# A change to a kernel

A Trainium2 kernel in Tile. Each change is traced through the code before it is run; then its result is given, and at the end why.

## The inputs

From the reference program:

~~~python
D_MODEL = 1024
BATCH = 1
SEQ = 256
DEPTH = 1
NSA_HEADS = 8
NSA_GROUPS = 2
NSA_HPG = NSA_HEADS // NSA_GROUPS
HEAD_DIM = 64
NSA_DIM = NSA_HEADS * HEAD_DIM
NSA_KV_DIM = NSA_GROUPS * HEAD_DIM
CMP_BLOCK = 32
CMP_STRIDE = 16
CMP_HIDDEN = 256
SEL_BLOCK = 64
SEL_TOPN = 16
WINDOW = 512
Q_BLOCK = 128
SEL_Q_BLOCK = 32
FORCE_BONUS = 1.0e4
ATTN_SCALE = HEAD_DIM ** -0.5
RWKV_HEADS = 8
RWKV_HEAD_DIM = 64
RWKV_DIM = RWKV_HEADS * RWKV_HEAD_DIM
LORA_W = 64
LORA_A = 64
LORA_G = 128
RWKV_GN_EPS = 64e-5
N_BUCKETS = 32
MAX_DISTANCE = 128
PEER_HEADS = 8
N_KEYS = 128
N_EXPERTS = N_KEYS * N_KEYS
PEER_KEY_DIM = 128
PEER_HALF = PEER_KEY_DIM // 2
PEER_TOPK = 16
PEER_TOKEN_BLOCK = 128
ALPHA = (2.0 * DEPTH) ** 0.25
BETA = (8.0 * DEPTH) ** -0.25
LN_EPS = 1e-5
NEG = -1e30
RWKV_COLS = 3 * RWKV_DIM + LORA_W + LORA_A + LORA_G
IN_SIZES = (NSA_DIM,) + (NSA_KV_DIM,) * 6 + (3 * NSA_HEADS, RWKV_COLS, 2 * D_MODEL)
D_IN = int(sum(IN_SIZES))
~~~

The reference program's inputs, by name, type and shape:

~~~text
x: float32 [1, 256, 1024]
ln_in_g: float32 [1024]
ln_in_b: float32 [1024]
rel_bias: float32 [32, 8]
w_in: float32 [1, 1024, 5144]
token_mu: float32 [1, 1792]
cmp_pos: float32 [1, 2, 32, 64]
cmp_w1: float32 [1, 2, 2048, 256]
cmp_b1: float32 [1, 2, 256]
cmp_w2: float32 [1, 2, 256, 64]
cmp_b2: float32 [1, 2, 64]
rwkv_w0: float32 [1, 512]
rwkv_w2: float32 [1, 64, 512]
rwkv_a0: float32 [1, 512]
rwkv_a2: float32 [1, 64, 512]
rwkv_g2: float32 [1, 128, 512]
rwkv_k_k: float32 [1, 512]
rwkv_k_a: float32 [1, 512]
rwkv_r_k: float32 [1, 8, 64]
rwkv_lnx_g: float32 [1, 512]
rwkv_lnx_b: float32 [1, 512]
w_o_nsa: float32 [1, 512, 1024]
w_o_rwkv: float32 [1, 512, 1024]
w_out: float32 [1, 1024, 1024]
ln_mix_g: float32 [1, 1024]
ln_mix_b: float32 [1, 1024]
peer_w_query: float32 [1, 1024, 1024]
peer_sub_keys: float32 [1, 8, 2, 128, 64]
peer_u: float32 [1, 16384, 1024]
peer_v: float32 [1, 16384, 1024]
ln_ffn_g: float32 [1, 1024]
ln_ffn_b: float32 [1, 1024]
~~~

## The kernel

This version passes the check below.

~~~python
import math
from contextlib import ExitStack
import numpy as np
import concourse.bass as bass
import concourse.tile as tile
from concourse import mybir
from concourse._compat import with_exitstack
F32 = mybir.dt.float32
I32 = mybir.dt.int32
U32 = mybir.dt.uint32
AF = mybir.ActivationFunctionType
OP = mybir.AluOpType
AX = mybir.AxisListType
S, D, P = 256, 1024, 128
NT = S // P
KD = D // P
NP = 4
D_IN = 5144
ALPHA = 2.0 ** 0.25
LN_EPS = 1e-5
GN_EPS = 64e-5
NEG = -1e30
DEC = -math.exp(-0.5)
GC0 = 0.044715
GC1 = math.sqrt(2.0 / math.pi)
LEVELS = 7
NW, NG, NT2 = 3, 4, 4
C_LO, C_G, C_K, C_R, C_V, C_KC, C_VC, C_Q, C_KS, C_KW, C_MG = 0, 1, 2, 6, 10, 14, 15, 16, 20, 21, 22
N_CH = 38
PRM = ["w0", "a0", "k_k", "k_a", "lnx_g", "lnx_b", "r_k"]
CONST = [("ident", 128), ("flip", 128), ("bones", 128), ("lvl", LEVELS * 128), ("scan1", NP * 129),
         ("cm31", 1), ("gsel", 8), ("iota", 16)]
def _const_tables():
    c = {}
    c["ident"] = np.eye(P, dtype=np.float32)
    c["flip"] = c["ident"][::-1]
    c["bones"] = np.kron(np.eye(2), np.ones((64, 64))).astype(np.float32)
    i = np.arange(P)
    lv = np.zeros((P, LEVELS, P), np.float32)
    for l in range(LEVELS):
        b = i >> l
        lv[:, l, :] = ((b[:, None] >> 1) == (b[None, :] >> 1)) & (b[:, None] == b[None, :] + 1)
    c["lvl"] = lv.reshape(P, -1)
    s1 = np.ones((P, NP, 129), np.float32)
    s1[:, :, 0] = 0.0
    c["scan1"] = s1.reshape(P, -1)
    c["cm31"] = (i >= 31).astype(np.float32)[:, None]
    c["gsel"] = (i[:, None] // 16 == np.arange(8)[None, :]).astype(np.float32)
    c["iota"] = np.tile(np.arange(16, dtype=np.float32), (P, 1))
    return np.concatenate([c[n] for n, _ in CONST], 1)
def _buckets(d):
    d = np.maximum(d, 0)
    large = 16 + (np.log(np.maximum(d, 1).astype(np.float32) / np.float32(16))
                  / np.float32(math.log(128 / 16)) * np.float32(16)).astype(np.int32)
    return np.where(d < 16, d, np.minimum(large, 31))
def layout(inp):
    a = {k: np.asarray(v) for k, v in inp.items()}
    f = np.ascontiguousarray
    o = {}
    o["x"] = a["x"].reshape(S, D)
    w = a["w_in"][0]
    NSA0 = 512 + 6 * 128
    RW0 = NSA0 + 24
    MG0 = RW0 + 1792
    cols = []
    cols += [np.arange(RW0 + 1536, RW0 + 1664), np.arange(RW0 + 1664, RW0 + 1792)]
    for base in (512, 0, 1024):
        cols += [np.arange(RW0 + base + 128 * c, RW0 + base + 128 * (c + 1)) for c in range(4)]
    cols += [np.arange(512, 640), np.arange(640, 768)]
    cols += [np.concatenate([np.arange(64 * i, 64 * i + 64), np.arange(64 * (4 + i), 64 * (5 + i))])
             for i in range(4)]
    cols += [np.arange(768, 896), np.arange(1024, 1152)]
    cols += [np.arange(MG0 + 128 * c, MG0 + 128 * (c + 1)) for c in range(16)]
    cols = np.concatenate(cols)
    o["wa"] = f(w[:, cols].reshape(KD, P, N_CH // 2, 2, P).transpose(2, 1, 3, 0, 4))
    cb = np.concatenate([np.arange(896, 1024), np.arange(1152, 1280)])
    o["wb"] = f(w[:, cb].reshape(KD, P, 256).transpose(1, 0, 2))
    o["wg"] = f(w[:, NSA0:NSA0 + 24].reshape(KD, P, 24).transpose(1, 0, 2))
    mu = a["token_mu"][0]
    rm = np.concatenate([np.arange(1536, 1792), np.arange(512, 1024), np.arange(0, 512), np.arange(1024, 1536)])
    prm = [mu[rm].reshape(14, P).T]
    for n in PRM:
        prm.append(a["rwkv_" + n][0].reshape(4, P).T)
    prm.append(a["cmp_b2"][0][:, None, :].repeat(2, 1).reshape(2, P).T)
    o["prm"] = f(np.concatenate(prm, 1))
    o["lora"] = f(np.concatenate([a["rwkv_w2"][0], a["rwkv_a2"][0]], 0))
    o["g2"] = a["rwkv_g2"][0]
    o["pos"] = f(a["cmp_pos"][0].reshape(2, 16, P).transpose(2, 0, 1))
    o["cw1"] = f(a["cmp_w1"][0].reshape(2, 16, P, 256).transpose(2, 0, 1, 3).reshape(P, 4, 2048).transpose(1, 0, 2))
    o["cb1"] = f(a["cmp_b1"][0].reshape(1, 512))
    o["cw2"] = f(a["cmp_w2"][0].reshape(2, 2, P, 64).transpose(2, 0, 1, 3))
    o["cb2"] = f(a["cmp_b2"][0][1:2])
    o["rel_bias"] = a["rel_bias"]
    wn = a["w_o_nsa"][0].reshape(2, 4, 64, D).transpose(1, 0, 2, 3).reshape(4, P, D)
    wr = a["w_o_rwkv"][0].reshape(4, P, D)
    o["wo"] = f(np.concatenate([wn, wr], 0).transpose(1, 0, 2))
    o["wout"] = f(a["w_out"][0].reshape(KD, P, D).transpose(1, 0, 2))
    o["wq"] = f(a["peer_w_query"][0].reshape(KD, P, 8, P).transpose(1, 2, 0, 3))
    o["sk"] = f(a["peer_sub_keys"][0].transpose(1, 3, 0, 2).reshape(P, 8, P))
    o["uv"] = np.concatenate([a["peer_u"][0], a["peer_v"][0]], 1)
    o["ln"] = f(np.stack([a["ln_in_g"], a["ln_in_b"], a["ln_mix_g"][0], a["ln_mix_b"][0],
                          a["ln_ffn_g"][0], a["ln_ffn_b"][0]], 0))
    o["cst"] = _const_tables()
    s_, t_ = np.arange(P)[:, None], np.arange(P)[None, :]
    am = np.stack([s_ < t_, s_ <= t_], 1)
    o["amask"] = f(am.astype(np.int32))
    u = np.arange(512)
    d = 384 - u - 1
    oh = (np.arange(32)[:, None] == _buckets(d)[None, :]) & (d >= 0)[None, :]
    o["oh1"] = oh.astype(np.float32)
    o["neg1"] = np.tile(np.where(d >= 0, 0.0, NEG).astype(np.float32), (8, 1))
    n = np.arange(16)
    t = np.arange(S)
    dd = t[:, None] - (16 * n[None, :] + 31)
    ok = (dd >= 0) & (n < 15)[None, :]
    oc = (np.arange(32)[:, None, None] == _buckets(dd)[None]) & ok[None]
    o["oh2"] = f(oc.astype(np.float32).reshape(32, NT, P, 4, 4).transpose(4, 0, 1, 3, 2).reshape(P, NT, 4, P))
    ng = np.where(ok, 0.0, NEG).astype(np.float32).reshape(NT, P, 1, 16).transpose(1, 0, 2, 3)
    o["neg2"] = f(np.broadcast_to(ng, (P, NT, 8, 16)))
    return o
@with_exitstack
def body(ctx: ExitStack, tc: tile.TileContext, I: dict, out: bass.AP, dbg=None, mark=lambda n: None):
    nc = tc.nc
    V, A, G, T, SY = nc.vector, nc.scalar, nc.gpsimd, nc.tensor, nc.sync
    cp = ctx.enter_context(tc.tile_pool(name="const", bufs=1))
    sb = ctx.enter_context(tc.tile_pool(name="sb", bufs=1))
    bk = ctx.enter_context(tc.tile_pool(name="blk", bufs=1))
    ps = ctx.enter_context(tc.tile_pool(name="psum", bufs=1, space=bass.MemoryType.PSUM))
    dr = ctx.enter_context(tc.tile_pool(name="dram", bufs=1, space=bass.MemoryType.DRAM))
    PSB = {"A": 2, "B": 3, "C": 2, "D": 1}
    def psum(shape, name, tag="C"):
        return ps.tile(shape, F32, name=name, tag=tag, bufs=PSB[tag])
    def wblk(shape, name):
        return bk.tile(shape, F32, name=name, tag="w", bufs=NW)
    def gblk(shape, name):
        return bk.tile(shape, F32, name=name, tag="g", bufs=NG)
    def tmp(shape, name, bufs=2):
        return sb.tile(shape, F32, name=name, tag="t_" + name, bufs=bufs)
    def bcast(ap, shape):
        return ap.to_broadcast(shape)
    def t2(shape, name, dt=F32):
        return sb.tile(shape, dt, name=name, tag="t2", bufs=NT2)
    def rt(shape, name):
        return sb.tile(shape, F32, name=name, tag="r_" + name)
    xs = []
    for ti in range(NT):
        x = sb.tile([P, D], F32, name="x", tag="t4", bufs=2)
        SY.dma_start(x, I["x"][ti * P:(ti + 1) * P, :])
        xs.append(x)
    hT = gblk([P, KD, S], "hT")
    ncst = sum(n for _, n in CONST)
    cst = cp.tile([P, ncst], F32, name="cst")
    A.dma_start(cst, I["cst"])
    cs, off = {}, 0
    for n, w in CONST:
        cs[n] = cst[:, off:off + w]
        off += w
    ident, bones = cs["ident"], cs["bones"]
    def ln_params(i):
        t = wblk([P, 2, D], "lnp")
        A.dma_start(t, bass.AP(tensor=I["ln"].tensor, offset=I["ln"].offset + 2 * i * D,
                               ap=[[0, P], [D, 2], [1, D]]))
        return t
    lnp = ln_params(0)
    prm = cp.tile([P, 14 + 28 + 2], F32, name="prm")
    A.dma_start(prm, I["prm"])
    mu = prm[:, 0:14]
    pr = {n: prm[:, 14 + 4 * i:18 + 4 * i] for i, n in enumerate(PRM)}
    b2k = prm[:, 42:43]
    wa = {}
    def load_wa(j):
        t = wblk([P, 2, KD, P], "wa")
        SY.dma_start(t, I["wa"][j])
        wa[j] = t
    for j in range(N_CH // 2):
        load_wa(j)
    lora = cp.tile([P, 512], F32, name="lora")
    A.dma_start(lora, I["lora"])
    g2 = cp.tile([P, 512], F32, name="g2")
    A.dma_start(g2, I["g2"])
    wg = sb.tile([P, KD, 24], F32, name="wg", tag="wg")
    A.dma_start(wg, I["wg"])
    amask = cp.tile([P, 2, P], I32, name="amask")
    A.dma_start(amask, I["amask"])
    pos = cp.tile([P, 2, 16], F32, name="pos")
    A.dma_start(pos, I["pos"])
    cb1 = t2([32, 512], "cb1")
    A.dma_start(cb1, bass.AP(tensor=I["cb1"].tensor, offset=I["cb1"].offset, ap=[[0, 32], [1, 512]]))
    cw2 = cp.tile([P, 2, 2, 64], F32, name="cw2")
    A.dma_start(cw2, I["cw2"])
    cb2 = cp.tile([P, 64], F32, name="cb2")
    A.dma_start(cb2, bass.AP(tensor=I["cb2"].tensor, offset=I["cb2"].offset, ap=[[0, P], [1, 64]]))
    sk = cp.tile([P, 8, P], F32, name="sk")
    A.dma_start(sk, I["sk"])
    def rsqrt_small(o, v, eps):
        x = tmp([P, 1], "rsx")
        t = tmp([P, 1], "rst")
        V.tensor_scalar(x, v, eps, None, op0=OP.add)
        oi = o.bitcast(I32)
        V.tensor_scalar(oi, x.bitcast(I32), 1, None, op0=OP.logical_shift_right)
        V.tensor_scalar(oi, oi, -1.0, float(0x5F3759DF), op0=OP.mult, op1=OP.add)
        for _ in range(4):
            V.scalar_tensor_tensor(t, o, x, o, op0=OP.mult, op1=OP.mult)
            V.tensor_scalar(t, t, -0.5, 1.5, op0=OP.mult, op1=OP.add)
            V.tensor_mul(o, o, t)
    def layer_norm(xin, lp, o):
        st = tmp([P, 2, 6], "lnst")
        xv = xin.rearrange("p (c f) -> p c f", c=2)
        for c in range(2):
            V.bn_stats(st[:, c, :], xv[:, c, :])
        mv = tmp([P, 2], "lnmv")
        V.bn_aggr(mv, st)
        rs = tmp([P, 1], "lnrs")
        rsqrt_small(rs, mv[:, 1:2], LN_EPS)
        V.tensor_scalar(o, xin, mv[:, 0:1], rs, op0=OP.subtract, op1=OP.mult)
        V.tensor_mul(o, o, lp[:, 0, :])
        V.tensor_add(o, o, lp[:, 1, :])
    def copy(i, o, s):
        if i % 2:
            A.activation(o, s, AF.Copy)
        else:
            V.tensor_copy(o, s)
    def transpose_to(dst, src, n, name, tag="C"):
        for k0 in range(0, n, 4):
            m = min(4, n - k0)
            p = psum([P, 4, P], name, tag)
            for k in range(m):
                T.transpose(p[:, k, :], src(k0 + k), ident)
            copy(k0 // 4, dst[:, k0:k0 + m, :], p[:, :m, :])
    mark('ln_in')
    hs = []
    for ti in range(NT):
        h = sb.tile([P, D], F32, name=f"h{ti}", tag=f"h{ti}")
        layer_norm(xs[ti], lnp, h)
        hs.append(h)
        transpose_to(hT[:, :, ti * P:(ti + 1) * P], lambda k: h[:, k * P:(k + 1) * P], KD, "pt")
    if dbg:
        dbg("hT", hT)
    wb = gblk([P, KD, 256], "wb")
    A.dma_start(wb, I["wb"])
    cw1 = []
    for i in range(4):
        t = gblk([P, 8, 256], "cw1")
        A.dma_start(t, I["cw1"][i].rearrange("p (j n) -> p j n", n=256))
        cw1.append(t)
    def proj_pair(j):
        p = psum([P, 2, S], "pp", "A")
        for c in range(2):
            for k in range(KD):
                T.matmul(p[:, c, :], wa[j][:, c, k, :], hT[:, k, :], start=k == 0, stop=k == KD - 1)
        return p
    mark('proj_rw')
    LOG = sb.tile([P, 2, S], F32, name="LOG", tag="LOG")
    KRV = [[sb.tile([P, 4, P], F32, name=f"{n}{ti}", tag=f"{n}{ti}") for n in ("KT", "RT", "VT")]
           for ti in range(NT)]
    for j in range(7):
        p = proj_pair(j)
        z = sb.tile([P, 2, S + 1], F32, name="z", tag=f"r_Tm{j % 2}")
        V.memset(z[:, :, 0:1], 0.0)
        A.activation(z[:, :, 1:], p, AF.Copy)
        d = sb.tile([P, 2, S], F32, name="zd", tag=f"r_Mm{j % 2}")
        G.tensor_sub(d, z[:, :, 0:S], z[:, :, 1:])
        for c in range(2):
            m = mu[:, 2 * j + c:2 * j + c + 1]
            if j == 0:
                V.scalar_tensor_tensor(LOG[:, c, :], d[:, c, :], m, z[:, c, 1:], op0=OP.mult, op1=OP.add)
            else:
                for ti in range(NT):
                    o = KRV[ti][(j - 1) // 2][:, 2 * ((j - 1) % 2) + c, :]
                    V.scalar_tensor_tensor(o, d[:, c, ti * P:(ti + 1) * P], m, z[:, c, 1 + ti * P:1 + (ti + 1) * P],
                                           op0=OP.mult, op1=OP.add)
    if dbg:
        dbg("LOG", LOG)
    ASB = [cp.tile([P, 4, 2, 2, P], F32, name=f"ASB{g}") for g in range(2)]
    for g in range(2):
        G.memset(ASB[g].rearrange("p a b c d -> p (a b c d)"), 0.0)
    hp0 = cp.tile([P, 8], F32, name="hp0")
    V.tensor_scalar(hp0[:, 0:4], pr["w0"], 0.5, None, op0=OP.mult)
    V.tensor_scalar(hp0[:, 4:8], pr["a0"], 0.5, None, op0=OP.mult)
    def c4(ap, n=P):
        return bcast(ap[:, :, None], [P, 4, n])
    def rwkv(ti, st_prev):
        sl = slice(ti * P, (ti + 1) * P)
        K, R, Vt = KRV[ti]
        lo = tmp([P, P], "lo", 1)
        A.activation(lo[0:64], LOG[0:64, 0, sl], AF.Tanh)
        A.activation(lo[64:128], LOG[64:128, 0, sl], AF.Copy)
        pw = psum([P, 4, P], "pw", "B")
        pa = psum([P, 4, P], "pa", "B")
        for c in range(4):
            T.matmul(pw[:, c, :], lora[0:64, c * P:(c + 1) * P], lo[0:64], start=True, stop=True)
            T.matmul(pa[:, c, :], lora[64:128, c * P:(c + 1) * P], lo[64:128], start=True, stop=True)
        ld = rt([P, 4, 129], "ld")
        V.memset(ld[:, :, 0:1], 0.0)
        aa = rt([P, 4, P], "aa")
        for c in range(4):
            A.activation(ld[:, c, 1:], pw[:, c, :], AF.Tanh, bias=hp0[:, c:c + 1], scale=0.5)
            A.activation(aa[:, c, :], pa[:, c, :], AF.Tanh, bias=hp0[:, 4 + c:5 + c], scale=0.5)
        V.tensor_scalar(ld[:, :, 1:], ld[:, :, 1:], 0.5 * DEC, 0.5 * DEC, op0=OP.mult, op1=OP.add)
        V.tensor_scalar(aa, aa, 0.5, 0.5, op0=OP.mult, op1=OP.add)
        L = rt([P, 4, 129], "L")
        V.tensor_tensor_scan(L.rearrange("p a b -> p (a b)"), cs["scan1"], ld.rearrange("p a b -> p (a b)"), 0.0,
                             op0=OP.mult, op1=OP.add)
        Lm = tmp([P, 4, 1], "Lm", 1)
        V.tensor_copy(Lm, L[:, :, 64:65])
        eLm = tmp([P, 4, 1], "eLm", 2)
        A.activation(eLm, Lm, AF.Exp)
        V.tensor_sub(L, L, bcast(Lm, [P, 4, 129]))
        Ep = rt([P, 4, 129], "Ep")
        A.activation(Ep, L, AF.Exp)
        En = ld
        A.activation(En, L, AF.Exp, scale=-1.0)
        kx = rt([P, 4, P], "kx")
        V.tensor_mul(kx, K, c4(pr["k_k"]))
        sq = sb.tile([P, 4, P], F32, name="sq", tag="r_Usb")
        V.tensor_mul(sq, kx, kx)
        pn = psum([P, 4, P], "pn", "B")
        T.matmul(pn.rearrange("p a b -> p (a b)"), bones, sq.rearrange("p a b -> p (a b)"), start=True, stop=True)
        A.activation(sq, pn, AF.Sqrt)
        V.tensor_scalar(sq, sq, 1e-12, None, op0=OP.max)
        V.reciprocal(sq, sq)
        V.tensor_mul(kx, kx, sq)
        k2 = rt([P, 4, P], "k2")
        V.scalar_tensor_tensor(k2, aa, -1.0, c4(pr["k_a"]), op0=OP.add, op1=OP.mult)
        V.scalar_tensor_tensor(k2, k2, 1.0, K, op0=OP.add, op1=OP.mult)
        AR = sb.tile([P, 4, 2, P], F32, name="AR", tag="ab", bufs=2)
        V.scalar_tensor_tensor(AR[:, :, 0, :], kx, -1.0, Ep[:, :, 0:P], op0=OP.mult, op1=OP.mult)
        V.tensor_mul(AR[:, :, 1, :], R, Ep[:, :, 1:])
        BK = sb.tile([P, 2, 4, P], F32, name="BK", tag="ab", bufs=2)
        V.tensor_mul(aa, kx, aa)
        V.tensor_mul(BK[:, 0], aa, En[:, :, 1:])
        V.tensor_mul(BK[:, 1], k2, En[:, :, 1:])
        V.tensor_mul(k2, k2, R)
        V.tensor_mul(k2, k2, c4(pr["r_k"]))
        pbn = psum([P, 4, P], "pn", "B")
        T.matmul(pbn.rearrange("p a b -> p (a b)"), bones, k2.rearrange("p a b -> p (a b)"), start=True, stop=True)
        bon = L[:, :, 0:P]
        V.tensor_mul(bon, pbn, Vt)
        gs = tmp([P, P], "gs", 1)
        A.activation(gs, LOG[:, 1, sl], AF.Tanh, scale=0.5)
        V.tensor_scalar(gs, gs, 0.5, 0.5, op0=OP.mult, op1=OP.add)
        Vn = sb.tile([P, 4, P], F32, name="Vn", tag="r_aa")
        transpose_to(Vn, lambda c: Vt[:, c, :], 4, "pt", "B")
        if dbg and ti == 0:
            dbg("kk", kx); dbg("Ep", Ep); dbg("AR", AR); dbg("BK", BK); dbg("bon", bon)
        if ti:
            V.tensor_mul(st_prev, st_prev, bcast(eLm, [P, 4, 64]))
        Usb = rt([P, 8, 64], "Usb")
        y = kx
        for g in range(2):
            heads = [(2 * g + i // 2, i % 2) for i in range(4)]
            As = ASB[g]
            for i, (c, b) in enumerate(heads):
                r = slice(64 * b, 64 * b + 64)
                pA = psum([P, 2, 2, P], "pA", "B")
                for q in range(2):
                    T.matmul(pA[:, q].rearrange("p a b -> p (a b)"), BK[r, q, c, :],
                             AR[r, c].rearrange("p a b -> p (a b)"), start=True, stop=True)
                V.copy_predicated(As[:, i], bcast(amask[:, None], [P, 2, 2, P]), pA)
            Tm = rt([P, 4, P], f"Tm{g}")
            Mm = rt([P, 4, P], f"Mm{g}")
            Z = rt([P, 4, P], f"Z{g}")
            idb = bcast(ident[:, None, :], [P, 4, P])
            def lvl(l):
                return bcast(cs["lvl"][:, None, l * P:(l + 1) * P], [P, 4, P])
            pz = psum([P, 4, P], "pz", "B")
            for i in range(4):
                T.transpose(pz[:, i, :], As[:, i, 0, 0, :], ident)
            V.tensor_mul(Z, pz, lvl(0))
            V.tensor_add(Tm, Z, idb)
            pm = psum([P, 4, P], "pz", "B")
            for i in range(4):
                T.transpose(pm[:, i, :], Tm[:, i, :], ident)
            A.activation(Mm, pm, AF.Copy)
            for l in range(1, LEVELS):
                pz = psum([P, 4, P], "pz", "B")
                for i in range(4):
                    T.matmul(pz[:, i, :], As[:, i, 0, 0, :], Tm[:, i, :], start=True, stop=True)
                V.tensor_mul(Z, pz, lvl(l))
                if l < LEVELS - 1:
                    pt_ = psum([P, 4, P], "pz", "B")
                    for i in range(4):
                        T.matmul(pt_[:, i, :], Mm[:, i, :], Z[:, i, :], start=True, stop=True)
                    V.tensor_add(Tm, pt_, Tm)
                pm = psum([P, 4, P], "pz", "B")
                for i in range(4):
                    T.matmul(pm[:, i, :], Z[:, i, :], Mm[:, i, :], start=True, stop=True)
                V.tensor_add(Mm, pm, Mm)
            W = rt([P, 4, 64], "W")
            for b in range(2):
                pW = psum([P, 2, 64], "pW", "B")
                r = slice(64 * b, 64 * b + 64)
                for q in range(2):
                    c = 2 * g + q
                    T.matmul(pW[:, q, :], As[:, 2 * q + b, 1, 0, :], Vn[:, c, r], start=True, stop=ti == 0)
                    if ti:
                        T.matmul(pW[:, q, :], AR[r, c, 0, :], st_prev[r, c, :], start=False, stop=True)
                copy(g, W[:, b:4:2, :], pW)
            pU = psum([P, 4, 64], "pW", "B")
            for i in range(4):
                T.matmul(pU[:, i, :], Mm[:, i, :], W[:, i, :], start=True, stop=True)
            copy(g + 1, Usb[:, 4 * g:4 * g + 4, :], pU)
            pY = psum([P, 2, P], "pY", "B")
            for i, (c, b) in enumerate(heads):
                r = slice(64 * b, 64 * b + 64)
                T.matmul(pY[r, c - 2 * g, :], Usb[:, 4 * g + i, :], As[:, i, 0, 1, :], start=True, stop=False)
                T.matmul(pY[r, c - 2 * g, :], Vn[:, c, r], As[:, i, 1, 1, :], start=False, stop=ti == 0)
                if ti:
                    T.matmul(pY[r, c - 2 * g, :], st_prev[r, c, :], AR[r, c, 1, :], start=False, stop=True)
            A.activation(y[:, 2 * g:2 * g + 2, :], pY, AF.Copy)
        st = None
        if ti == 0:
            BKn = [sb.tile([P, 4, P], F32, name=f"BKn{q}", tag=f"r_Tm{q}") for q in range(2)]
            for q in range(2):
                transpose_to(BKn[q], lambda c: BK[:, q, c, :], 4, "pt", "B")
            pS = psum([P, 4, 64], "pW", "B")
            for c in range(4):
                for b in range(2):
                    r = slice(64 * b, 64 * b + 64)
                    T.matmul(pS[r, c, :], BKn[0][:, c, r], Usb[:, 2 * c + b, :], start=True, stop=False)
                    T.matmul(pS[r, c, :], BKn[1][:, c, r], Vn[:, c, r], start=False, stop=True)
            st = cp.tile([P, 4, 64], F32, name="state")
            V.tensor_mul(st, pS, bcast(Ep[:, :, 128:129], [P, 4, 64]))
        sq = ld[:, :, 0:P]
        f2 = lambda t: t.rearrange("p a b -> p (a b)")
        pm1 = psum([P, 4, P], "pn", "B")
        T.matmul(f2(pm1), bones, f2(y), start=True, stop=True)
        V.scalar_tensor_tensor(y, pm1, -1.0 / 64, y, op0=OP.mult, op1=OP.add)
        V.tensor_mul(sq, y, y)
        pv1 = psum([P, 4, P], "pn", "B")
        T.matmul(pv1, bones, sq, start=True, stop=True)
        V.tensor_scalar(sq, pv1, 1.0 / 64, GN_EPS, op0=OP.mult, op1=OP.add)
        A.activation(sq, sq, AF.Sqrt)
        V.reciprocal(sq, sq)
        V.tensor_mul(y, y, sq)
        for c in range(4):
            V.tensor_scalar(y[:, c, :], y[:, c, :], pr["lnx_g"][:, c:c + 1], pr["lnx_b"][:, c:c + 1],
                            op0=OP.mult, op1=OP.add)
        V.tensor_add(y, y, bon)
        pg = psum([P, 4, P], "pw", "B")
        for c in range(4):
            T.matmul(pg[:, c, :], g2[:, c * P:(c + 1) * P], gs, start=True, stop=True)
        yr = k2
        V.tensor_mul(yr, y, pg)
        return yr, st
    mark('rwkv0')
    yr0, st = rwkv(0, None)
    mark('bias')
    oh1 = t2([32, 512], "oh1")
    G.dma_start(oh1, I["oh1"])
    rb = cp.tile([32, 8], F32, name="rb")
    G.dma_start(rb, I["rel_bias"])
    neg1 = t2([8, 512], "neg1")
    G.dma_start(neg1, I["neg1"])
    rbd = cp.tile([P, 4, 8], F32, name="rbd")
    G.memset(rbd, 0.0)
    for q in range(4):
        G.dma_start(rbd[32 * q:32 * q + 32, q, :], I["rel_bias"])
    oh2 = sb.tile([P, NT, 4, P], F32, name="oh2", tag="t4", bufs=2)
    G.dma_start(oh2, I["oh2"])
    CB = cp.tile([P, NT, 8, 16], F32, name="CB")
    G.dma_start(CB, I["neg2"])
    pb = psum([8, 512], "pb")
    T.matmul(pb, rb, oh1, start=True, stop=True)
    ext = t2([8, 512], "ext")
    V.tensor_add(ext, pb, neg1)
    extd = dr.tile([8, 512], F32, name="extd")
    G.dma_start(extd, ext)
    BH = cp.tile([P, 8, 256], F32, name="BH")
    for q in range(4):
        hk = t2([P, 2, 256], "hk")
        G.dma_start(hk, bass.AP(tensor=extd.tensor, offset=extd.offset + 128 + 1024 * q,
                                ap=[[1, P], [512, 2], [1, 256]]))
        ph = psum([P, 2, 256], "pcb")
        T.matmul(ph.rearrange("p a b -> p (a b)"), cs["flip"], hk.rearrange("p a b -> p (a b)"), start=True, stop=True)
        V.tensor_copy(BH[:, 2 * q:2 * q + 2, :], ph)
    for ti in range(NT):
        pc = psum([P, 16, 8], "pcb")
        for n4 in range(4):
            T.matmul(pc[:, 4 * n4:4 * n4 + 4, :], oh2[:, ti, n4, :], rbd.rearrange("p a b -> p (a b)"),
                     start=True, stop=True)
        V.tensor_add(CB[:, ti], pc.rearrange("p n h -> p h n"), CB[:, ti])
    def plain_pair(j, name, short=False):
        p = proj_pair(j)
        t = t2([P, 2, S], name) if short else sb.tile([P, 2, S], F32, name=name, tag=name)
        copy(j, t, p)
        return t
    mark('proj_nsa')
    CC = plain_pair(C_KC // 2, "CC", True)
    QT = [plain_pair(C_Q // 2 + i, f"QT{i}") for i in range(2)]
    KK = plain_pair(C_KS // 2, "KK")
    VN = sb.tile([P, NT, 280], F32, name="VN", tag="VN")
    for ti in range(NT):
        p = psum([P, 280], "pp", "A")
        for k in range(KD):
            T.matmul(p[:, 0:256], hT[:, k, ti * P:(ti + 1) * P], wb[:, k, :], start=k == 0, stop=k == KD - 1)
        for k in range(KD):
            T.matmul(p[:, 256:280], hT[:, k, ti * P:(ti + 1) * P], wg[:, k, :], start=k == 0, stop=k == KD - 1)
        copy(ti, VN[:, ti, :], p)
    if dbg:
        dbg("VN", VN)
    mark('cmp')
    p1 = psum([32, 512], "pc1")
    for kv in range(2):
        X = t2([P, 16, 2, 16], "X")
        for g in range(2):
            ks = t2([P, 272], "ks")
            V.memset(ks[:, 240:272], 0.0)
            G.dma_start(ks[0:64, 0:256], CC[64 * g:64 * g + 64, kv, :])
            G.dma_start(ks[64:128, 0:255], CC[64 * g:64 * g + 64, kv, 1:256])
            kap = ks[:]
            src = bass.AP(tensor=kap.tensor, offset=kap.offset, ap=[list(kap.ap[0]), [2, 8], [16, 16]])
            V.tensor_add(X[:, 0:8, g, :], src, bcast(pos[:, kv, 0:8, None], [P, 8, 16]))
            src = bass.AP(tensor=kap.tensor, offset=kap.offset + 16, ap=[list(kap.ap[0]), [2, 8], [16, 16]])
            V.tensor_add(X[:, 8:16, g, :], src, bcast(pos[:, kv, 8:16, None], [P, 8, 16]))
        for jj in range(16):
            T.matmul(p1[:, kv * 256:kv * 256 + 256], X[:, jj].rearrange("p g n -> p (g n)"),
                     cw1[2 * kv + jj // 8][:, jj % 8, :], start=jj == 0, stop=jj == 15)
    u = t2([32, 512], "cu")
    V.tensor_add(u, p1, cb1)
    u2 = t2([32, 512], "cu2")
    V.tensor_mul(u2, u, u)
    V.tensor_scalar(u2, u2, GC0, 1.0, op0=OP.mult, op1=OP.add)
    V.tensor_mul(u2, u2, u)
    A.activation(u2, u2, AF.Tanh, scale=GC1)
    V.scalar_tensor_tensor(u, u2, 1.0, u, op0=OP.add, op1=OP.mult)
    pT = psum([P, 4, 32], "pc2")
    for i in range(4):
        T.transpose(pT[:, i, :], u[:, i * P:(i + 1) * P], ident[0:32, 0:32])
    HT = cp.tile([P, 4, 32], F32, name="HT")
    V.tensor_copy(HT, pT)
    pk = psum([P, 32], "pc3")
    w2d = t2([P, 2, 2, 64], "w2d")
    V.tensor_copy(w2d, bcast(cw2[:, 0, :, None, :], [P, 2, 2, 64]))
    for m in range(2):
        T.matmul(pk, w2d[:, m].rearrange("p a b -> p (a b)"), HT[:, m, :], start=m == 0, stop=m == 1)
    kcT = cp.tile([P, 16], F32, name="kcT")
    for g in range(2):
        V.tensor_scalar(kcT[64 * g:64 * g + 64, :], pk[64 * g:64 * g + 64, 16 * g:16 * g + 16], 0.5,
                        b2k[64 * g:64 * g + 64, :], op0=OP.mult, op1=OP.add)
    HV = t2([P, 2, 4, 32], "HV")
    V.tensor_copy(HV, bcast(HT[:, 2:4, None, :], [P, 2, 4, 32]))
    pv = psum([P, 64], "pc4")
    for m in range(2):
        T.matmul(pv, HV[:, m].rearrange("p a b -> p (a b)"), cw2[:, 1, m, :], start=m == 0, stop=m == 1)
    vt = tmp([P, 64], "vt", 1)
    V.scalar_tensor_tensor(vt, pv, 0.5, cb2, op0=OP.mult, op1=OP.add)
    VC = cp.tile([P, 4, 2, 64], F32, name="VC")
    for g in range(8):
        V.tensor_scalar(VC[:, g // 2, g % 2, :], vt, cs["gsel"][:, g:g + 1], None, op0=OP.mult)
    if dbg:
        dbg("kcT", kcT); dbg("VC", VC)
    TG = [gblk([P, 16, P], "TG0"), sb.tile([P, 16, P], F32, name="TG1", tag="TG1")]
    mark('gates')
    for j in range(8):
        p = proj_pair(C_MG // 2 + j)
        for ti in range(NT):
            A.activation(TG[ti][:, 2 * j:2 * j + 2, :], p[:, :, ti * P:(ti + 1) * P], AF.Tanh, scale=0.5)
    def nsa(ti):
        sl = slice(ti * P, (ti + 1) * P)
        ns = P * (ti + 1)
        gt = tmp([P, 8, 3], "gt", 1)
        A.activation(gt.rearrange("p a b -> p (a b)"), VN[:, ti, 256:280], AF.Tanh, scale=0.5)
        V.tensor_scalar(gt, gt, 0.5, 0.5, op0=OP.mult, op1=OP.add)
        lc = tmp([P, 8, 16], "lc", 1)
        for b in range(2):
            pL = psum([P, 4, 16], "pL")
            r = slice(64 * b, 64 * b + 64)
            for i in range(4):
                T.matmul(pL[:, i, :], QT[i // 2][r, i % 2, sl], kcT[r, :], start=True, stop=True)
            V.scalar_tensor_tensor(lc[:, 4 * b:4 * b + 4], pL, 0.125, CB[:, ti, 4 * b:4 * b + 4], op0=OP.mult, op1=OP.add)
        cmx = tmp([P, 8], "cmx", 1)
        V.tensor_reduce(cmx, lc, axis=AX.X, op=OP.max)
        V.tensor_sub(lc, lc, bcast(cmx[:, :, None], [P, 8, 16]))
        A.activation(lc, lc, AF.Exp)
        V.tensor_reduce(cmx, lc, axis=AX.X, op=OP.add)
        V.reciprocal(cmx, cmx)
        V.tensor_mul(cmx, cmx, gt[:, :, 0])
        if ti == 0:
            V.tensor_scalar(cmx, cmx, cs["cm31"], None, op0=OP.mult)
        Pc = tmp([P, 4, 2, 16], "Pc", 1)
        V.tensor_mul(Pc.rearrange("p i b n -> p b i n"), lc.rearrange("p (b i) n -> p b i n", b=2),
                     bcast(cmx.rearrange("p (b i) -> p b i", b=2)[:, :, :, None], [P, 2, 4, 16]))
        pct = psum([P, P], "pt")
        T.transpose(pct, Pc.rearrange("p i b n -> p (i b n)"), ident)
        PcT = tmp([P, P], "PcT", 1)
        A.activation(PcT, pct, AF.Copy)
        pO = psum([P, 4, P], "pO", "D")
        for i in range(4):
            T.matmul(pO[:, i, :], VC[:, i].rearrange("p g d -> p (g d)"), PcT, start=True, stop=False)
            for b in range(2):
                h = 4 * b + i
                r = slice(64 * b, 64 * b + 64)
                pq = psum([P, 2, 256], "pq")
                for w in range(2):
                    T.matmul(pq[:, w, 0:ns], QT[i // 2][r, i % 2, sl], KK[r, w, 0:ns], start=True, stop=True)
                s_ = t2([P, 2, 256], "s")
                V.scalar_tensor_tensor(s_[:, :, 0:ns], pq[:, :, 0:ns], 0.125,
                                       bcast(BH[:, h:h + 1, 256 - ns:256], [P, 2, ns]), op0=OP.mult, op1=OP.add)
                sm = tmp([P, 3, 2], "sm", 4)
                V.tensor_reduce(sm[:, 0], s_[:, :, 0:ns], axis=AX.X, op=OP.max, negate=True)
                for w in range(2):
                    A.activation(s_[:, w, 0:ns], s_[:, w, 0:ns], AF.Exp, bias=sm[:, 0, w:w + 1],
                                 accum_out=sm[:, 1, w:w + 1])
                V.reciprocal(sm[:, 2], sm[:, 1])
                V.tensor_mul(sm[:, 2], sm[:, 2], gt[:, h, 1:3])
                for w in range(2):
                    V.tensor_scalar(s_[:, w, 0:ns], s_[:, w, 0:ns], sm[:, 2, w:w + 1], None, op0=OP.mult)
                px = psum([P, 2, 2, P], "pq")
                for w in range(2):
                    for c in range(ti + 1):
                        T.transpose(px[:, w, c, :], s_[:, w, c * P:(c + 1) * P], ident)
                pt_ = t2([P, 2, 2, P], "pTs")
                copy(b, pt_[:, :, 0:ti + 1, :], px[:, :, 0:ti + 1, :])
                for w in range(2):
                    for c in range(ti + 1):
                        T.matmul(pO[r, i, :], VN[:, c, w * P + 64 * b:w * P + 64 * b + 64], pt_[:, w, c, :],
                                 start=False, stop=w == 1 and c == ti)
        yn = t2([P, 4, P], "yn")
        A.activation(yn, pO, AF.Copy)
        return yn
    def merge(ti, yn, yr):
        sl = slice(ti * P, (ti + 1) * P)
        wo = []
        for q in range(4):
            t = wblk([P, 2, D], "wo")
            SY.dma_start(t, I["wo"][:, 2 * q:2 * q + 2, :])
            wo.append(t)
        mT = sb.tile([P, 8, P], F32, name="mT", tag="t4", bufs=2)
        for jg in range(2):
            pp = []
            for side, y in enumerate((yn, yr)):
                p = psum([P, 4, P], "pm")
                for j in range(4):
                    for c in range(4):
                        T.matmul(p[:, j, :], wo[2 * side + c // 2][:, c % 2, (4 * jg + j) * P:(4 * jg + j + 1) * P],
                                 y[:, c, :], start=c == 0, stop=c == 3)
                pp.append(p)
            m = mT[:, 4 * jg:4 * jg + 4, :]
            V.scalar_tensor_tensor(m, TG[ti][:, 4 * jg:4 * jg + 4, :], 1.0, pp[0], op0=OP.add, op1=OP.mult)
            m2 = t2([P, 4, P], "m2")
            V.scalar_tensor_tensor(m2, TG[ti][:, 8 + 4 * jg:12 + 4 * jg, :], 1.0, pp[1], op0=OP.add, op1=OP.mult)
            V.tensor_add(m, m, m2)
        wo2 = []
        for q in range(4):
            t = wblk([P, 2, D], "wo")
            SY.dma_start(t, I["wout"][:, 2 * q:2 * q + 2, :])
            wo2.append(t)
        h = hs[ti]
        A.activation(h, h, AF.Copy, scale=ALPHA)
        for n in range(2):
            p = psum([P, 512], "pm")
            for k in range(KD):
                T.matmul(p, mT[:, k, :], wo2[k // 2][:, k % 2, n * 512:(n + 1) * 512], start=k == 0, stop=k == KD - 1)
            V.scalar_tensor_tensor(h[:, n * 512:(n + 1) * 512], p, 0.5, h[:, n * 512:(n + 1) * 512],
                                   op0=OP.mult, op1=OP.add)
        lp = ln_params(1)
        layer_norm(h, lp, h)
        xT = sb.tile([P, 8, P], F32, name="x2T", tag="t4", bufs=2)
        transpose_to(xT, lambda k: h[:, k * P:(k + 1) * P], KD, "pt")
        return h, xT
    def retrieve(ti, xT):
        GATE = tmp([P, 8, 16], "GATE", 2)
        IDU = sb.tile([P, 8, 16], U32, name="IDU", tag="IDU", bufs=2)
        wq = []
        for q in range(4):
            t = wblk([P, 2, KD, P], "wq")
            SY.dma_start(t, I["wq"][:, 2 * q:2 * q + 2, :, :])
            wq.append(t)
        for hd in range(8):
            pq = psum([P, P], "pr")
            for k in range(KD):
                T.matmul(pq, wq[hd // 2][:, hd % 2, k, :], xT[:, k, :], start=k == 0, stop=k == KD - 1)
            qs = tmp([P, P], "qs", 2)
            A.activation(qs, pq, AF.Copy)
            sc = tmp([P, 2, P], "sc", 2)
            for p_ in range(2):
                pc = psum([P, P], "pr")
                r = slice(64 * p_, 64 * p_ + 64)
                T.matmul(pc, qs[r, :], sk[r, hd, :], start=True, stop=True)
                A.activation(sc[:, p_, :], pc, AF.Copy)
            tv = tmp([P, 2, 16], "tv", 2)
            tix = sb.tile([P, 2, 16], U32, name="tix", tag="tix", bufs=2)
            for p_ in range(2):
                V.max(tv[:, p_, 0:8], sc[:, p_, :])
                V.max_index(tix[:, p_, 0:8], tv[:, p_, 0:8], sc[:, p_, :])
                V.match_replace(sc[:, p_, :], tv[:, p_, 0:8], sc[:, p_, :], -3e38)
                V.max(tv[:, p_, 8:16], sc[:, p_, :])
                V.max_index(tix[:, p_, 8:16], tv[:, p_, 8:16], sc[:, p_, :])
            cand = tmp([P, 16, 16], "cand", 2)
            V.tensor_add(cand, bcast(tv[:, 0, :, None], [P, 16, 16]), bcast(tv[:, 1, None, :], [P, 16, 16]))
            cf = cand.rearrange("p a b -> p (a b)")
            top = tmp([P, 16], "top", 2)
            ps_ = sb.tile([P, 2, 16], U32, name="posn", tag="posn", bufs=2)
            V.max(top[:, 0:8], cf)
            V.max_index(ps_[:, 0, 0:8], top[:, 0:8], cf)
            V.match_replace(cf, top[:, 0:8], cf, -3e38)
            V.max(top[:, 8:16], cf)
            V.max_index(ps_[:, 0, 8:16], top[:, 8:16], cf)
            V.tensor_scalar(ps_[:, 1, :], ps_[:, 0, :], 15, None, op0=OP.bitwise_and)
            V.tensor_scalar(ps_[:, 0, :], ps_[:, 0, :], 4, None, op0=OP.logical_shift_right)
            pf = tmp([P, 2, 16], "pf", 2)
            V.tensor_copy(pf, ps_)
            tf = tmp([P, 2, 16], "tf", 2)
            V.tensor_copy(tf, tix)
            V.tensor_scalar(tf[:, 0, :], tf[:, 0, :], 128.0, None, op0=OP.mult)
            eq = tmp([P, 2, 16, 16], "eq", 1)
            for q in range(2):
                V.tensor_tensor(eq[:, q], bcast(pf[:, q, :, None], [P, 16, 16]),
                                bcast(cs["iota"][:, None, :], [P, 16, 16]), op=OP.is_equal)
                V.tensor_mul(eq[:, q], eq[:, q], bcast(tf[:, q, None, :], [P, 16, 16]))
            pf2 = tmp([P, 2, 16], "pf2", 2)
            V.tensor_reduce(pf2, eq, axis=AX.X, op=OP.add)
            V.tensor_add(IDU[:, hd, :], pf2[:, 0, :], pf2[:, 1, :])
            nm = tmp([P, 3], "nm", 2)
            V.tensor_scalar(nm[:, 0:1], top[:, 0:1], -1.0, None, op0=OP.mult)
            A.activation(top, top, AF.Exp, bias=nm[:, 0:1], accum_out=nm[:, 1:2])
            V.reciprocal(nm[:, 2:3], nm[:, 1:2])
            V.tensor_scalar(GATE[:, hd, :], top, nm[:, 2:3], 0.5, op0=OP.mult, op1=OP.mult)
            yield hd, IDU[:, hd, :], GATE[:, hd, :]
        if dbg and ti == 0:
            dbg("IDX", IDU); dbg("GATE", GATE)
    def peer(ti, x2, xT):
        mark(f"ret{ti}")
        acc = [psum([P, 512], f"acc{n}", "A") for n in range(2)]
        prev = None
        for r in retrieve(ti, xT):
            if prev:
                mark(f"exp{ti}")
                experts(ti, x2, acc, *prev)
                mark(f"ret{ti}")
            prev = r
        mark(f"exp{ti}")
        experts(ti, x2, acc, *prev)
        return acc
    def experts(ti, x2, acc, hd, idx, gate):
        for k in range(16):
            uv = gblk([P, 2, D], "uv")
            G.indirect_dma_start(out=uv.rearrange("p a b -> p (a b)"), out_offset=None, in_=I["uv"],
                                 in_offset=bass.IndirectOffsetOnAxis(ap=idx[:, k:k + 1], axis=0))
            t = tmp([P, 3], "ht", 4)
            h, a, b = t[:, 0:1], t[:, 1:2], t[:, 2:3]
            V.tensor_tensor_reduce(out=uv[:, 0, :], in0=uv[:, 0, :], in1=x2, scale=1.0, scalar=0.0, op0=OP.mult,
                                   op1=OP.add, accum_out=h)
            V.tensor_scalar(a, h, h, GC0, op0=OP.mult, op1=OP.mult)
            V.scalar_tensor_tensor(a, a, 1.0, h, op0=OP.add, op1=OP.mult)
            A.activation(b, a, AF.Tanh, scale=GC1)
            V.scalar_tensor_tensor(b, b, 1.0, h, op0=OP.add, op1=OP.mult)
            dg = tmp([P, P], "dg", 2)
            V.tensor_scalar(dg, ident, b, gate[:, k:k + 1], op0=OP.mult, op1=OP.mult)
            for n in range(2):
                T.matmul(acc[n], dg, uv[:, 1, n * 512:(n + 1) * 512], start=hd == 0 and k == 0,
                         stop=hd == 7 and k == 15)
    def finish(ti, x2, acc):
        lp = ln_params(2)
        o = sb.tile([P, D], F32, name="o", tag="t4", bufs=2)
        for n in range(2):
            V.scalar_tensor_tensor(o[:, n * 512:(n + 1) * 512], x2[:, n * 512:(n + 1) * 512], ALPHA, acc[n],
                                   op0=OP.mult, op1=OP.add)
        layer_norm(o, lp, o)
        SY.dma_start(out[ti * P:(ti + 1) * P, :], o)
    def mix(ti):
        yr = yr0
        if ti:
            mark(f'rwkv{ti}')
            yr, _ = rwkv(ti, st)
        mark(f'nsa{ti}')
        yn = nsa(ti)
        mark(f'merge{ti}')
        if dbg and ti == dbg.ti:
            dbg("yr", yr); dbg("yn", yn)
        return merge(ti, yn, yr)
    x2a, xTa = mix(0)
    if dbg and dbg.ti == 0:
        dbg("x2", x2a)
        if dbg.stop == "mix":
            return
    acc0 = peer(0, x2a, xTa)
    if dbg and dbg.stop == "ret":
        return
    x2b, xTb = mix(1)
    if dbg and dbg.ti == 1:
        dbg("x2", x2b)
    mark("fin0")
    finish(0, x2a, acc0)
    acc1 = peer(1, x2b, xTb)
    mark("fin1")
    finish(1, x2b, acc1)
def kernel(**inputs):
    import concourse.bacc as bacc
    from concourse.bass_utils import run_bass_kernel_spmd
    arrs = layout(inputs)
    nc = bacc.Bacc("TRN2", target_bir_lowering=False, num_devices=1)
    feeds, aps = {}, {}
    for n, a in arrs.items():
        aps[n] = nc.dram_tensor(f"in_{n}_dram", a.shape, mybir.dt.from_np(a.dtype), kind="ExternalInput").ap()
        feeds[f"in_{n}_dram"] = np.ascontiguousarray(a)
    o = nc.dram_tensor("out_0_dram", (S, D), F32, kind="ExternalOutput").ap()
    with tile.TileContext(nc) as tc:
        body(tc, aps, o)
    r = run_bass_kernel_spmd(nc, [feeds], core_ids=[0])
    return r.results[0]["out_0_dram"].reshape(1, S, D)
~~~

## The check

Each version is built for the chip and then run in the instruction-level simulator with its race detector on. The run must end, and the outputs must be finite and agree with the reference within bounds. A version can fail by a data race, a semaphore race, a deadlock, NaN or inf, wrong values, a read of memory that it has not written, or a refusal by the build. The simulator fills memory that was never written with NaN and refuses most reads of bytes that still belong to an earlier tile. Tile gives a tile its slot at its first write; tiles of one tag take their slots in the order in which the code first writes them, while other ready work may be reordered; a deadlock over slots is found when the kernel is built.

## Change 1, to the kernel above

~~~diff
--- before.py
+++ after.py
@@ -24,7 +24,7 @@
 GC0 = 0.044715
 GC1 = math.sqrt(2.0 / math.pi)
 LEVELS = 7
-NW, NG, NT2 = 3, 4, 4
+NG, NT2 = 7, 4
 C_LO, C_G, C_K, C_R, C_V, C_KC, C_VC, C_Q, C_KS, C_KW, C_MG = 0, 1, 2, 6, 10, 14, 15, 16, 20, 21, 22
 N_CH = 38
 PRM = ["w0", "a0", "k_k", "k_a", "lnx_g", "lnx_b", "r_k"]
@@ -131,7 +131,7 @@
     def psum(shape, name, tag="C"):
         return ps.tile(shape, F32, name=name, tag=tag, bufs=PSB[tag])
     def wblk(shape, name):
-        return bk.tile(shape, F32, name=name, tag="w", bufs=NW)
+        return bk.tile(shape, F32, name=name, tag="g", bufs=NG)
     def gblk(shape, name):
         return bk.tile(shape, F32, name=name, tag="g", bufs=NG)
     def tmp(shape, name, bufs=2):
@@ -216,10 +216,7 @@
         V.tensor_mul(o, o, lp[:, 0, :])
         V.tensor_add(o, o, lp[:, 1, :])
     def copy(i, o, s):
-        if i % 2:
-            A.activation(o, s, AF.Copy)
-        else:
-            V.tensor_copy(o, s)
+        A.activation(o, s, AF.Copy)
     def transpose_to(dst, src, n, name, tag="C"):
         for k0 in range(0, n, 4):
             m = min(4, n - k0)
@@ -386,6 +383,7 @@
                 for i in range(4):
                     T.matmul(pm[:, i, :], Z[:, i, :], Mm[:, i, :], start=True, stop=True)
                 V.tensor_add(Mm, pm, Mm)
+                yield None, None
             W = rt([P, 4, 64], "W")
             for b in range(2):
                 pW = psum([P, 2, 64], "pW", "B")
@@ -442,9 +440,10 @@
             T.matmul(pg[:, c, :], g2[:, c * P:(c + 1) * P], gs, start=True, stop=True)
         yr = k2
         V.tensor_mul(yr, y, pg)
-        return yr, st
+        yield yr, st
     mark('rwkv0')
-    yr0, st = rwkv(0, None)
+    for yr0, st in rwkv(0, None):
+        pass
     mark('bias')
     oh1 = t2([32, 512], "oh1")
     G.dma_start(oh1, I["oh1"])
@@ -550,12 +549,6 @@
         V.tensor_scalar(VC[:, g // 2, g % 2, :], vt, cs["gsel"][:, g:g + 1], None, op0=OP.mult)
     if dbg:
         dbg("kcT", kcT); dbg("VC", VC)
-    TG = [gblk([P, 16, P], "TG0"), sb.tile([P, 16, P], F32, name="TG1", tag="TG1")]
-    mark('gates')
-    for j in range(8):
-        p = proj_pair(C_MG // 2 + j)
-        for ti in range(NT):
-            A.activation(TG[ti][:, 2 * j:2 * j + 2, :], p[:, :, ti * P:(ti + 1) * P], AF.Tanh, scale=0.5)
     def nsa(ti):
         sl = slice(ti * P, (ti + 1) * P)
         ns = P * (ti + 1)
@@ -616,9 +609,17 @@
                     for c in range(ti + 1):
                         T.matmul(pO[r, i, :], VN[:, c, w * P + 64 * b:w * P + 64 * b + 64], pt_[:, w, c, :],
                                  start=False, stop=w == 1 and c == ti)
+                yield None
         yn = t2([P, 4, P], "yn")
         A.activation(yn, pO, AF.Copy)
-        return yn
+        yield yn
+    TG = [gblk([P, 16, P], "TG0"), sb.tile([P, 16, P], F32, name="TG1", tag="TG1")]
+    def gates():
+        mark('gates')
+        for j in range(8):
+            p = proj_pair(C_MG // 2 + j)
+            for ti in range(NT):
+                A.activation(TG[ti][:, 2 * j:2 * j + 2, :], p[:, :, ti * P:(ti + 1) * P], AF.Tanh, scale=0.5)
     def merge(ti, yn, yr):
         sl = slice(ti * P, (ti + 1) * P)
         wo = []
@@ -720,37 +721,44 @@
             yield hd, IDU[:, hd, :], GATE[:, hd, :]
         if dbg and ti == 0:
             dbg("IDX", IDU); dbg("GATE", GATE)
-    def peer(ti, x2, xT):
+    def peer(ti, acc, x2, xT):
         mark(f"ret{ti}")
-        acc = [psum([P, 512], f"acc{n}", "A") for n in range(2)]
         prev = None
         for r in retrieve(ti, xT):
-            if prev:
-                mark(f"exp{ti}")
-                experts(ti, x2, acc, *prev)
-                mark(f"ret{ti}")
+            if not prev:
+                prev = r
+                yield
+                for n in range(2):
+                    acc[n] = psum([P, 512], f"acc{n}", "A")
+                continue
+            mark(f"exp{ti}")
+            for _ in experts(ti, x2, acc, *prev):
+                yield
+            mark(f"ret{ti}")
             prev = r
         mark(f"exp{ti}")
-        experts(ti, x2, acc, *prev)
-        return acc
+        for _ in experts(ti, x2, acc, *prev):
+            yield
     def experts(ti, x2, acc, hd, idx, gate):
         for k in range(16):
             uv = gblk([P, 2, D], "uv")
             G.indirect_dma_start(out=uv.rearrange("p a b -> p (a b)"), out_offset=None, in_=I["uv"],
                                  in_offset=bass.IndirectOffsetOnAxis(ap=idx[:, k:k + 1], axis=0))
-            t = tmp([P, 3], "ht", 4)
-            h, a, b = t[:, 0:1], t[:, 1:2], t[:, 2:3]
+            t = tmp([P, 4], "ht", 4)
+            h, a, b, c = (t[:, i:i + 1] for i in range(4))
             V.tensor_tensor_reduce(out=uv[:, 0, :], in0=uv[:, 0, :], in1=x2, scale=1.0, scalar=0.0, op0=OP.mult,
                                    op1=OP.add, accum_out=h)
             V.tensor_scalar(a, h, h, GC0, op0=OP.mult, op1=OP.mult)
             V.scalar_tensor_tensor(a, a, 1.0, h, op0=OP.add, op1=OP.mult)
             A.activation(b, a, AF.Tanh, scale=GC1)
-            V.scalar_tensor_tensor(b, b, 1.0, h, op0=OP.add, op1=OP.mult)
+            V.tensor_scalar(c, h, gate[:, k:k + 1], None, op0=OP.mult)
+            V.scalar_tensor_tensor(b, b, 1.0, c, op0=OP.add, op1=OP.mult)
             dg = tmp([P, P], "dg", 2)
-            V.tensor_scalar(dg, ident, b, gate[:, k:k + 1], op0=OP.mult, op1=OP.mult)
+            A.activation(dg, ident, AF.Copy, scale=b)
             for n in range(2):
                 T.matmul(acc[n], dg, uv[:, 1, n * 512:(n + 1) * 512], start=hd == 0 and k == 0,
                          stop=hd == 7 and k == 15)
+            yield
     def finish(ti, x2, acc):
         lp = ln_params(2)
         o = sb.tile([P, D], F32, name="o", tag="t4", bufs=2)
@@ -763,29 +771,47 @@
         yr = yr0
         if ti:
             mark(f'rwkv{ti}')
-            yr, _ = rwkv(ti, st)
+            for yr, _ in rwkv(ti, st):
+                yield
         mark(f'nsa{ti}')
-        yn = nsa(ti)
+        for yn in nsa(ti):
+            yield
+        if ti == 0:
+            gates()
         mark(f'merge{ti}')
-        if dbg and ti == dbg.ti:
-            dbg("yr", yr); dbg("yn", yn)
-        return merge(ti, yn, yr)
-    x2a, xTa = mix(0)
+        x2, xT = merge(ti, yn, yr)
+        res[ti] = (x2, xT)
+        yield
+    res = {}
+    for _ in mix(0):
+        pass
+    xa = res[0]
     if dbg and dbg.ti == 0:
-        dbg("x2", x2a)
+        dbg("x2", xa[0])
         if dbg.stop == "mix":
             return
-    acc0 = peer(0, x2a, xTa)
-    if dbg and dbg.stop == "ret":
-        return
-    x2b, xTb = mix(1)
+    side = mix(1)
+    n = 0
+    acc0, acc1 = {}, {}
+    main = peer(0, acc0, *xa)
+    for _ in main:
+        n += 1
+        if n >= 24 and n % 2:
+            next(side, None)
+            mark("exp0")
+    for _ in side:
+        pass
     if dbg and dbg.ti == 1:
-        dbg("x2", x2b)
+        dbg("x2", res[1][0])
+    xb = res[1]
+    main = peer(1, acc1, *xb)
+    next(main)
     mark("fin0")
-    finish(0, x2a, acc0)
-    acc1 = peer(1, x2b, xTb)
+    finish(0, xa[0], acc0)
+    for _ in main:
+        pass
     mark("fin1")
-    finish(1, x2b, acc1)
+    finish(1, xb[0], acc1)
 def kernel(**inputs):
     import concourse.bacc as bacc
     from concourse.bass_utils import run_bass_kernel_spmd
~~~

### Trace

1. The hunks, in order.
- Constants: `NW` goes, `NG` becomes 7.
- `wblk`: `lnp`, `wa`, `wo`, `wq` move from tag "w" to tag "g" (7 slots).
- `copy`: always ScalarE.
- `rwkv`, `nsa`: become generators; they touch PSUM tags "B", "C", "D" and tag "t2".
- The gates block moves into `gates()`, called after `nsa(0)`; it writes TG0 (tag "g"), TG1 and PSUM "A".
- `peer`: generator; `acc` (PSUM "A") is created after the first `retrieve` result.
- `experts`: new column `c`, `ht` becomes [P, 4], `dg` is made on ScalarE.
- Driver: `mix(1)` is interleaved into `peer(0)`; `finish(0)` comes after the first step of `peer(1)`.

2. Space. Every block tile is 8 KiB per partition (`[P, 2, D]` fp32 = 8192 B; `[P, 16, P]` = 8192 B). Before, 3 + 4 slots; after, 7 slots: 56 KiB both times. PSUM stays 2+3+2+1 = 8 banks. `ht` grows by 4 B.

3. Tag "g" at the start. First writes go in code order. `hT` is created first, but first written in `transpose_to(hT[...])` under `mark('ln_in')`. The code writes, in order:
- `lnp`: `A.dma_start(t, ...)` in `ln_params(0)`, write 1.
- `for j in range(N_CH // 2): load_wa(j)`: wa0 to wa18, `SY.dma_start(t, I["wa"][j])`, writes 2 to 20.
- `hT`: the `copy` in `transpose_to`, write 21.
- `wb`, write 22; `cw1[0..3]`, writes 23 to 26.
- TG0 in `gates()`, write 27.

4. Slots by hand, `bufs=7`. `lnp` takes slot 1, wa0 to wa5 take slots 2 to 7. All seven are held. wa6 needs a release.
- `lnp` is read by `V.tensor_mul(o, o, lp[:, 0, :])` and `V.tensor_add(o, o, lp[:, 1, :])` for ti = 0 and 1. These write `h0`, `h1` (own tags) from `xs` (tag "t4", 2 tiles in 2 slots). Neither needs `hT`, so `lnp` is released, and wa6 takes its slot.
- Held now: wa0 to wa6. wa7 needs another release.
- The only reader of any `wa[j]` is `T.matmul(p[:, c, :], wa[j][:, c, k, :], hT[:, k, :], ...)` in `proj_pair`, which also reads `hT`.

5. Can `hT` get a slot ahead of wa7? It is now a tile of the same tag as `wa`, and its first write stands after all nineteen loads in the code. By the ordering rule it follows wa7 to wa18. The chain: `hT` write waits for the wa7 write; wa7 waits for a free slot; a free slot needs `proj_pair(0)` to finish; `proj_pair(0)` reads `hT`. The cycle is closed. In the passing version `wa` sat in tag "w" and `hT` was the first write of tag "g", so `hT` did not wait for the loads; the hunk in `wblk` removes that separation.

6. Would the tag survive if `hT` took the slot freed by `lnp`? Held: `hT`, wa0 to wa5. `proj_pair(0..6)` free seven in turn, admitting wa6 to wa12; held then `hT`, wa7 to wa12. `plain_pair` uses j = 14//2 = 7, 8, 9 and 20//2 = 10, freeing four and admitting wa13 to wa16. Held: `hT`, wa11 to wa16, seven tiles. wa11 to wa16 are read only by `gates()` (`C_MG // 2 + j` = 11 to 18), which writes TG0, an eighth tile of the tag, with `p` in PSUM "A" (2 slots) released only by those activations. Two `proj_pair` calls can run, freeing wa11 and wa12, but wa17 and wa18 come next in write order and fill them; `wb` still has no slot, and TG0 follows `wb` and `cw1`. A second cycle of the same kind lies behind the first.

7. `copy` on ScalarE. Sources are PSUM fp32 tiles, destinations SBUF views such as `W[:, b:4:2, :]`. The Trainium skill's page "PSUM — Partial Sum Buffer" gives ScalarE read access to PSUM. `AF.Copy` preserves the values, and Tile orders same-bank accesses of two engines.

8. `experts` arithmetic. Before: dg = ident · ((tanh+1)·h) · gate. After: `c` = h·gate, `b` = (tanh+1)·c, `dg` = ident·b with `scale=b` a [P, 1] SBUF operand. The product is equal. `c` is written by `V.tensor_scalar(c, h, ...)` before its read. The page "ScalarE: Activation LUTs" allows a per-partition pointer as scale; whether `AF.Copy` has a further restriction on it, the Trainium skill does not say.

9. Generators. `for yr0, st in rwkv(0, None)` ends on `yield yr, st`; `for yn in nsa(ti)` ends on `yield yn`. The final values are bound. `rwkv` yields 2×6+1 = 13 times, `nsa` 8+1 = 9, `merge` once: 23 steps of `side`. `main` yields 1 + 128 = 129 times; odd n from 25 drive steps 1 to 23 at n = 25 to 69, and `res[1]` is set before use.

10. Shared slots in the interleave. `acc0` holds both "A" slots from n = 2; `mix(1)` uses no "A" tile, since `gates()` runs only for ti = 0. `acc1` is created after `finish(0)` has read `acc0`. Tag "t4" (2 slots): `xTa` stays held until head 7 of `retrieve(0)`, which is written after n = 97 (head j ≥ 2 follows n = 1+16(j−1)). `merge(1)` at n = 69 writes `mT`, then `xTb`, which takes `mT`'s slot. `o` of `finish(0)` finds `xTa`'s slot free. PSUM "C": `retrieve` yields with its tiles already copied out, `nsa` likewise. Tag "g" at n = 69: `wq[2]`, `wq[3]` held, four `wo`, one `uv` = 7, which fits. These places show no cycle.

11. Weighing. The cycle of step 5 follows from the printed write order and holds on every schedule; it is met when the kernel is built, before any value is computed. Step 6 gives a second slot cycle should the first be passed. The only other candidate is a refusal of the pointer scale in step 8, which nothing printed establishes. The forecast is a deadlock over tag "g" found at build.

Verdict before the run: it deadlocks (chance of passing: 3 in 100).

### Result

The version deadlocked.

~~~text
DeadlockException: Deadlock detected!
Tile z_298 (needed by I-299, InstMemset from kernel.py::256) is waiting for a slot of tag 'r_Tm0' of pool 'sb' (bufs=1); all of that tag's slots are held by z_248.
Tile z_324 (needed by I-325, InstMemset from kernel.py::256) is waiting for a slot of tag 'r_Tm1' of pool 'sb' (bufs=1); all of that tag's slots are held by z_272.
Tile ld_2196 (needed by I-2197, InstMemset from kernel.py::291) is waiting for a slot of tag 'r_ld' of pool 'sb' (bufs=1); all of that tag's slots are held by ld_431.
Tile pt_202 (needed by I-203, InstMatmult from kernel.py::225) is waiting for a slot of tag 'C' of pool 'psum' (bufs=2); all of that tag's slots are held by pt_163, pt_169.
Tile wa_94 (needed by I-95, InstDMACopy from kernel.py::173) is waiting for a slot of tag 'g' of pool 'blk' (bufs=7); all of that tag's slots are held by wa_80, wa_82, wa_84, wa_86, wa_88, wa_90, wa_92.
If the tiles on a line above must be live at the same time, raise bufs= for their tag or give some of them another tag.
  line 825, in kernel: with tile.TileContext(nc) as tc:
~~~

## Trying a fix

Steps 4 and 5 found this: wa_80 to wa_92 are wa0 to wa6 in tag 'g' (bufs=7), and wa_94 is wa7. A repair must write hT before the tag fills; the same slip at TG0 (step 6) needs wa11 to wa18 loaded inside gates().

~~~diff
--- before.py
+++ after.py
@@ -173,5 +173,5 @@
         SY.dma_start(t, I["wa"][j])
         wa[j] = t
-    for j in range(N_CH // 2):
+    for j in range(5):
         load_wa(j)
     lora = cp.tile([P, 512], F32, name="lora")
@@ -234,4 +234,6 @@
     if dbg:
         dbg("hT", hT)
+    for j in range(5, C_MG // 2):
+        load_wa(j)
     wb = gblk([P, KD, 256], "wb")
     A.dma_start(wb, I["wb"])
@@ -618,4 +620,5 @@
         mark('gates')
         for j in range(8):
+            load_wa(C_MG // 2 + j)
             p = proj_pair(C_MG // 2 + j)
             for ti in range(NT):
~~~

lnp, wa0 to wa4 and hT fill seven slots exactly. Then wa5 to wa10, wb and cw1 enter in the order of use. In gates(), wa11 precedes TG0 and wa12 follows it, so hT, TG0 and one wa tile suffice. Space is unchanged. The remaining risks are the interleaved driver, whose later slots count out, and the pointer scale on AF.Copy, which the first deadlock may have hidden. Passing is likely. Chance of passing: 85 in 100.

The patched version passed the check.

The pass confirms that the new write order has no slot cycle; it was not run on a chip, and no hunk was tested alone. The patch cures the fault and keeps one seven-slot tag. "must write hT before the tag fills" is too strong: in a full tag `hT` could still take the slot of `lnp`. "needs wa11 to wa18 loaded inside gates()" is too strong as well: `hT`, TG0 and five `wa` tiles fit in seven slots, so wa11 to wa15 could be loaded before `gates()`, after `cw1`. Given up is the early place of these loads in the write order: wa11 now follows `cw1`, and wa12 to wa18 follow the first write of TG0.

## Why change 1 failed

The deciding rule is the check's: tiles of one tag are first written in code order, so when all slots of a tag are held, at least one holder must be releasable without any tile of that tag that has yet to be written. Before the change the loads used tag "w", and `hT` was the first write of tag "g". The patch writes `hT` while a slot is still free; wa0 to wa4 still need `hT` for their release, which does no harm because `hT` no longer waits for the release of any of them.

On a chip. The build stops while the instructions are being ordered, so no program exists and nothing reaches a chip.

The trace in hindsight. The forecast before the first run was right, and steps 4 and 5 decided it. Two details of other steps are false. Step 6 lets two `proj_pair` calls of `gates()` run, but the two "A" tiles of the `VN` loop are written earlier in the code and need `wb`, so those calls cannot start and wa11 and wa12 are never freed; the second cycle closes sooner than the step says. Step 10 counts `wq[2]` as held at n = 69, but its last reader, head 5, follows n = 65, so only `wq[3]` must stay and the count is 6, not 7.

The second cycle of step 6 was not run; the patched version lacks it, since wa11 to wa18 load inside `gates()`, after `wb` and `cw1`, and only wa11 comes before TG0. The doubt of step 8 is settled for the build and the simulator only: the patch leaves `A.activation(dg, ident, AF.Copy, scale=b)` untouched and passes. The slot counts of step 10 concern lines that the patch also keeps, and they gave no cycle there.

To carry over. When a change merges two pool tags, list the first writes of the merged tag in code order and fill the slots by hand. Wherever the slots are full and a further tile is to be written, check that some holder can be released without that tile or any later one of the tag. A holder may need a later tile if that tile can get its slot from elsewhere.
